# A change to a kernel

A Trainium2 kernel in Tile. Each change is traced through the code before it is run; then its result is given, and at the end why.

## The inputs

From the reference program:

~~~python
D_MODEL = 2048
BATCH = 1
SEQ = 256
DEPTH = 1
CHUNK = 64
N_MIXERS = 4
CONV_KERNEL = 31
LN_EPS = 1e-5
RWKV_HEAD_DIM = 64
RWKV_HEADS = D_MODEL // RWKV_HEAD_DIM
DECAY_LORA = 96
AAA_LORA = 96
GATE_LORA = 256
GN_EPS = 64e-5
SHORT_KERNEL = 3
FOX_HEAD_DIM = 128
FOX_HEADS = D_MODEL // FOX_HEAD_DIM
Q_BLOCK = 128
D_FF = 4 * D_MODEL
RMS_EPS = 1e-6
D_MIX = D_MODEL
D_POOL = D_MIX // 2
POOL_WINDOWS = (2, 4, 8, 16)
N_POOL_GROUPS = len(POOL_WINDOWS)
POOL_GROUP = D_POOL // N_POOL_GROUPS
D_ATTN = D_MIX - D_POOL
N_HEADS = 8
HEAD_DIM = D_ATTN // N_HEADS
IDX_HEADS = 16
IDX_DIM = 64
INDEXER_SCALE = (IDX_HEADS * IDX_DIM) ** -0.5
MAX_TOPK = 256
N_BUCKETS = 32
MAX_DISTANCE = 128
PEER_HEADS = 8
PEER_KEYS = 128
N_EXPERTS = PEER_KEYS * PEER_KEYS
PEER_QDIM = 256
PEER_HALF = PEER_QDIM // 2
PEER_TOPK = 16
PEER_CHUNK = 128
ALPHA = (2 * DEPTH) ** 0.25
BETA = (8 * DEPTH) ** -0.25
NEG_INF = -1e30
D_IN = sum(SPLIT_SIZES)
_drawn_inputs = setup_inputs
def setup_inputs(seed=0):
    out = dict(first_inputs(seed))
    for name, value in second_inputs(seed + 1).items():
        if name != "x":
            out[name + "_2"] = value
    return out
def setup_inputs(seed=0):
    import zlib
    import numpy as np
    out = dict(_drawn_inputs(seed))
    spreads = {}
    factors = {'norm1_g': 3.041,
     'cc_b_in': 3.117,
     'cc_ln_g': 2.944,
     'cc_ln_b': 3.298,
     'ln2_b_2': 2.79,
     'norm2_g': 3.358,
     'cc_dw_b': 3.354,
     'cc_b_out': 3.996}
    for name, (base, spread) in spreads.items():
        noise = np.random.default_rng([zlib.crc32(name.encode()), seed]).standard_normal(out[name].shape)
        drawn = base * np.exp(spread * noise) if base else spread * noise
        out[name] = __import__('jax').numpy.asarray(drawn.astype(out[name].dtype))
    for name, factor in factors.items():
        out[name] = (out[name] * factor).astype(out[name].dtype)
    return out
~~~

## The kernel

This version passes the check below. Parts that the changes do not touch are left out, as marked.

~~~python
import math
from contextlib import ExitStack, contextmanager
from functools import partial
import numpy as np
import concourse.bass as bass
import concourse.tile as tile
from concourse import mybir
from concourse._compat import with_exitstack
F32 = mybir.dt.float32
F32R = mybir.dt.float32r
BF16 = mybir.dt.bfloat16
U32 = mybir.dt.uint32
AF = mybir.ActivationFunctionType
OP = mybir.AluOpType
AX = mybir.AxisListType
T = 256
D = 2048
KT = 16
NEG = -1e30
GONE = -3e38
ALPHA = 2.0 ** 0.25
CAND = [(a, 16 // (a + 1)) for a in range(16)]
STARTS = [sum(n for _, n in CAND[:a]) for a in range(16)]
NCAND = sum(n for _, n in CAND)
NM = 4
NPOOL = {'X': 9, 'Y': 7, 0: 7, 1: 7, 15: 5}
NPE = {15: 12}
DIAG_AT = 13
EARLY = 1
NGX = 2
FINAL_POOL = 10
FINAL_ORDER = (0, 2, 10, 4, 6, 12, 8, 14)
FINAL_DVE = (8, 9)
APOOL = 2
WHOLE = (0, 1, 3, 5, 7, 9, 11, 13, 15)
PACE = (0, 0, 2, 6, 7, 7, 7, 7, 7, 7, 7, 7)
LO_GATE = (0, 1)
LO_FROM = 7
NORM_AT = (0.5, 1)
NDEF = 3
RANK_AT = ((3, 1), (3, 3), (4, 1), (4, 3), (5, 2), (6, 1), (7, 1))
LO_Q = (1, 0)
W_AT = ((2, 4, 6, 7), (1, 3, 5, 7))
SECOND_AT = (2, 2)
END_AT = (6, 1)
V_G1, V_G2, V_BIN, V_DWB, V_LNG, V_LNB, V_BOUT, V_FG, V_PS, V_L1G, V_L1B, V_L2G, V_L2B = \
    0, 16, 32, 64, 80, 96, 112, 128, 144, 152, 168, 184, 200
NV = 216
@with_exitstack
def tile_body(ctx: ExitStack, tc: tile.TileContext, xT, vec, dw, w_ccin, w_ccout, w_m1, w_m2,
              w_p, w_ki, pool_w, rel_bias, bucket, w_o, w_q, subk, w_u, w_v, out):
    nc = tc.nc
    PE, ACT, DVE, POOL = nc.tensor, nc.scalar, nc.vector, nc.gpsimd
    const = ctx.enter_context(tc.tile_pool(name="const", bufs=1))
    slots = ctx.enter_context(tc.tile_pool(name="slots", bufs=1))
    wpool = ctx.enter_context(tc.tile_pool(name="wpool", bufs=3))
    work = ctx.enter_context(tc.tile_pool(name="work", bufs=2))
    psum = ctx.enter_context(tc.tile_pool(name="psum", bufs=4, space=bass.MemoryType.PSUM))
    dram = ctx.enter_context(tc.tile_pool(name="dram", bufs=1, space=bass.MemoryType.DRAM))
    cur = [work]
    diag = {}
    @contextmanager
    def phase(name):
        with tc.tile_pool(name=name, bufs=2) as p:
            cur.append(p)
            yield p
            cur.pop()
    def slot(i, shape, dtype=F32, name="s"):
        return slots.tile(shape, dtype, name=f"{name}{i}", tag=f"S{i}", bufs=1)
    def pair(i, j):
        return [slot(i, [128, 8, 2, T], F32R, "A"), slot(j, [128, 8, 2, T], F32R, "A")]
    def aux(shape=None, name="aux"):
        return psum.tile(shape or [128, 512], F32, name=name, tag="aux", bufs=4)
    def bank():
        return psum.tile([128, 512], F32, name="mm", tag="mm", bufs=4)
    def wk(name, shape=None, dtype=F32, bufs=2, tag=None):
        return work.tile(shape or [128, T], dtype, name=name, tag=tag or name, bufs=bufs)
    def pk(name, shape=None, dtype=F32, bufs=2, tag=None):
        return cur[-1].tile(shape or [128, T], dtype, name=name, tag=tag or name, bufs=bufs)
    x = slot(0, [128, KT, T], name="x")
    raw0 = []
    for i in range(4):
        nc.sync.dma_start(x[:, 4 * i:4 * i + 4], xT[:, 4 * i:4 * i + 4])
        raw0.append(wpool.tile([128, 4, 256], F32, name="wraw", tag="wraw", bufs=5))
        nc.sync.dma_start(raw0[i], w_ccin[0, i])
    vc = const.tile([128, NV], F32, name="vc")
    nc.gpsimd.dma_start(vc, vec)
    dwt = const.tile([128, KT, 31], F32, name="dwt")
    nc.gpsimd.dma_start(dwt, dw)
    ones = const.tile([128, 128], F32, name="ones")
    POOL.memset(ones, 1.0)
    jp = const.tile([128, T], F32, name="jp")
    POOL.iota(jp, pattern=[[1, T]], base=0, channel_multiplier=-1, allow_small_or_imprecise_dtypes=True)
    ident = const.tile([128, 128], F32, name="ident")
    DVE.tensor_scalar(ident, jp[:, :128], 0.0, None, op0=OP.is_equal)
    iota = const.tile([128, 128], F32, name="iota")
    POOL.iota(iota, pattern=[[1, 128]], base=0, channel_multiplier=0, allow_small_or_imprecise_dtypes=True)
    def col(v, i):
        return vc[:, v + i:v + i + 1]
    def blk(b):
        return slice(128 * b, 128 * b + 128)
    def sub(eng, out_, a, b):
        return eng.tensor_tensor(out_, a, b, OP.subtract)
    lo_eng = [[DVE]]
    nchunk = [0]
    def split_w(src, n=256):
        raw = wpool.tile([128, 4, 256], F32, name="wraw", tag="wraw", bufs=5)
        nc.sync.dma_start(raw[:, :, :n] if n < 256 else raw, src)
        hi = wpool.tile([128, 4, 256], F32R, name="whi", tag="whi", bufs=4)
        lo = wpool.tile([128, 4, 256], F32R, name="wlo", tag="wlo", bufs=4)
        m = 128 if n < 256 else 256
        ACT.activation(hi[:, :, :m], raw[:, :, :m], AF.Copy)
        engs = lo_eng[0]
        sub(engs[nchunk[0] % len(engs)], lo[:, :, :m], raw[:, :, :m], hi[:, :, :m])
        nchunk[0] += 1
        return hi, lo, raw
    def mm3(ps, hi, lo, k, o, A, kt, fine=False):
        cs = blk(o)
        a = A[kt // 8][:, kt % 8]
        if fine:
            PE.matmul(ps[:, :T], hi[:, k, cs], a[:, 0], start=kt == 0, stop=False)
            PE.matmul(ps[:, :T], hi[:, k, cs], a[:, 1], start=False, stop=False)
        else:
            PE.matmul(ps, hi[:, k, cs], a, start=kt == 0, stop=False)
        PE.matmul(ps[:, :T], lo[:, k, cs], a[:, 0], start=False, stop=kt == KT - 1)
    def groups(srcs, A, evac, gis, fine=False, after=(), mid=None, mm=mm3):
        ps = [[bank(), bank()] for _ in gis]
        n = 0
        for c in range(4):
            w = []
            for s in srcs:
                with ExitStack() as behind:
                    if n > 2:
                        for i in after:
                            behind.enter_context(tc.issue_after(i.ins))
                    w.append(split_w(s[c]))
                n += 1
            if mid:
                mid(c)
            if c < 3:
                todo = [(i, o, k) for k in range(4) for i in range(len(gis)) for o in range(2)]
            else:
                todo = [(i, o, k) for i in range(len(gis)) for o in range(2) for k in range(4)]
            for j, (i, o, k) in enumerate(todo):
                if mid and 2 * j == len(todo):
                    mid(c + 0.5)
                mm(ps[i][o], w[i][0], w[i][1], k, o, A, 4 * c + k, fine)
        for i, g in enumerate(gis):
            for o in range(2):
                evac(2 * g + o, ps[i][o])
    def group(src, A, evac, gi, fine=False, mid=None):
        groups([src], A, evac, [gi], fine, mid=mid)
    def cross(ps, bias=None):
        c = wk("cross", bufs=3)
        if bias is None:
            ACT.activation(c, ps[:, T:], AF.Copy)
        else:
            ACT.activation(c, ps[:, T:], AF.Identity, bias=bias)
        return c
    def gathered(ps, dst, bias=None):
        c = cross(ps, bias)
        return DVE.tensor_tensor(dst, ps[:, :T], c, OP.add)
    def put_split(A, kt, src, eng=None):
        hi = A[kt // 8][:, kt % 8, 0]
        a = ACT.activation(hi, src, AF.Copy)
        return a, sub(eng or DVE, A[kt // 8][:, kt % 8, 1], src, hi)
    class Stat:
        def __init__(self, plain, n, two=False, late=2):
            self.two = two
            self.nlate = late
            self.kinds = (["s"] if plain else []) + ["q"]
            self.n = n
            self.acc = {}
            self.cnt = {k: 0 for k in self.kinds}
            self.late = {}
            self.ps = None
        def _add(self, k, ap):
            i = self.cnt[k]
            self.cnt[k] += 1
            if self.two:
                if i < 2:
                    self.acc[i] = ap
                else:
                    d = wk("acc" + "sq"[i % 2], bufs=1) if i < 4 else self.acc[i % 2]
                    if i % 2:
                        POOL.tensor_tensor(d, ap, self.acc[1], OP.add)
                    else:
                        DVE.tensor_tensor(d, ap, self.acc[0], OP.add)
                    self.acc[i % 2] = d
                if i == self.n - 1:
                    self.acc[k], self.late[k] = self.acc[0], [self.acc[1]]
            elif i >= self.n - self.nlate and i > 0:
                self.late.setdefault(k, []).append(ap)
            elif i == 0:
                self.acc[k] = ap
            else:
                d = wk("acc" + k, bufs=1) if i == 1 else self.acc[k]
                POOL.tensor_tensor(d, ap, self.acc[k], OP.add)
                self.acc[k] = d
        def add(self, ap, plain=True):
            if "s" in self.kinds and plain:
                self._add("s", ap)
            sq = wk("sq", bufs=4)
            ACT.activation(sq, ap, AF.Square)
            self._add("q", sq)
        def _sum(self, aps, last):
            seq = [(i * 2 + b, ap[k], b) for ap in aps for i, k in enumerate(self.kinds) for b in range(2)]
            for j, (c, ap, b) in enumerate(seq):
                PE.matmul(self.ps[:, c:c + 1], ap[:, blk(b)], ones[:, :1], start=self.ps_new,
                          stop=last and j == len(seq) - 1)
                self.ps_new = False
        def early(self, c=2):
            if c != 2:
                return
            self.ps = aux()
            self.ps_new = True
            self._sum([self.acc], False)
        def finish(self):
            late = [{k: v[j] for k, v in self.late.items()} for j in range(len(self.late.get("q", ())))]
            if self.ps is None:
                self.ps = aux()
                self.ps_new = True
                late.insert(0, self.acc)
            self._sum(late, True)
            return self.ps
    def small(name):
        return wk("t_" + name, [128, 2], bufs=2)
    def rsqrt2(v):
        s = small("sq")
        ACT.activation(s, v, AF.Sqrt)
        y = small("y")
        DVE.reciprocal(y, s)
        t = small("n")
        DVE.tensor_tensor(t, y, y, OP.mult)
        DVE.scalar_tensor_tensor(t, t, -0.5, v, op0=OP.mult, op1=OP.mult)
        r = small("r")
        DVE.scalar_tensor_tensor(r, t, 1.5, y, op0=OP.add, op1=OP.mult)
        return r
    def spread(ps, i, v):
        dg = wk("sq", [128, 2, 128], bufs=4)
        DVE.tensor_tensor(dg, ident[:, None, :].to_broadcast([128, 2, 128]),
                          v[:, :, None].to_broadcast([128, 2, 128]), OP.mult)
        PE.matmul(ps[:, 256 * i:256 * i + 256], ones, dg.rearrange("p b t -> p (b t)"), start=True, stop=True)
    def rms_scale(stat):
        ps = stat.finish()
        v = small("v")
        DVE.tensor_scalar(v, ps[:, :2], 1.0 / D, 1e-6, op0=OP.mult, op1=OP.add)
        return rsqrt2(v)
    class Layer:
        def __init__(self):
            self.st = Stat(True, KT)
            self.st.cnt["s"] = 0
            self.ps = None
            self.tiles = []
            self.nm = None
        def first(self, o, ap):
            self.tiles.append(ap)
            if o == NM - 1:
                self.ps = aux()
                for i, t in enumerate(self.tiles):
                    PE.matmul(self.ps[:, :T], ones, t, start=i == 0, stop=i == NM - 1)
                self.nm = wk("nm", bufs=1)
                ACT.activation(self.nm, self.ps[:, :T], AF.Copy, scale=-1.0 / (128 * NM))
                for t in self.tiles:
                    DVE.tensor_tensor(t, t, self.nm, OP.add)
                    self.st.add(t)
        def rest(self, ap, shifted=True):
            if not shifted:
                DVE.tensor_tensor(ap, ap, self.nm, OP.add)
            self.st.add(ap)
        def scales(self):
            ps = self.st.finish()
            m2 = small("m2")
            DVE.tensor_scalar(m2, ps[:, :2], 1.0 / D, None, op0=OP.mult)
            DVE.tensor_tensor(m2, m2, m2, OP.mult)
            v = small("v")
            DVE.tensor_scalar(v, ps[:, 2:4], 1.0 / D, 1e-5, op0=OP.mult, op1=OP.add)
            DVE.tensor_tensor(v, v, m2, OP.subtract)
            self.r = rsqrt2(v)
            self.sum = ps
        def spread(self):
            self.po = [aux(), aux()]
            spread(self.po[0], 0, self.r)
            dr = small("dr")
            DVE.scalar_tensor_tensor(dr, self.sum[:, :2], 1.0 / D, self.r, op0=OP.mult, op1=OP.mult)
            spread(self.po[1], 0, dr)
        def finish(self):
            self.scales()
            self.spread()
        def apply(self, ap, dst):
            DVE.tensor_tensor(dst, ap, self.po[0][:, :T], OP.mult)
            return DVE.tensor_tensor(dst, dst, self.po[1][:, :T], OP.subtract)
    gx = slot(7, [128, KT, T], name="gx")
    A = pair(1, 2)
    h = slot(6, [128, KT, T], name="h")
    conv = slot(3, [128, KT, T], name="conv")
    ln = Layer()
    lo_eng[0] = [POOL]
    def load_w(src):
        raw = wpool.tile([128, 4, 256], F32, name="wraw", tag="wraw", bufs=5)
        nc.sync.dma_start(raw, src)
        return raw
    def whole(raws, src, hold):
        for c in range(4):
            for k in range(4):
                kt = 4 * c + k
                for j in range(2):
                    PE.matmul(hold[j][:, :T], raws[c][:, k, blk(j)], src[:, kt], start=kt == 0, stop=kt == KT - 1)
    def halves(ws, hold):
        for c in range(4):
            hi, lo, _ = ws[c]
            for k in range(4):
                kt = 4 * c + k
                a = A[kt // 8][:, kt % 8]
                for j in range(2):
                    d = hold[j][:, :T]
                    PE.matmul(d, hi[:, k, blk(j)], a[:, 0], start=kt == 0, stop=False)
                    PE.matmul(d, hi[:, k, blk(j)], a[:, 1], start=False, stop=False)
                    PE.matmul(d, lo[:, k, blk(j)], a[:, 0], start=False, stop=kt == KT - 1)
    def ev_conv(o, ps, scale=None):
        sg = ring("sg", sgs)
        u = us[o % 3]
        val, gate = ps[0][:, :T], ps[1][:, :T]
        if scale is not None:
            DVE.tensor_tensor(sg, gate, scale, OP.mult)
            gate = sg
            v = ring("sg", sgs)
            DVE.tensor_tensor(v, val, scale, OP.mult)
            val = v
        ACT.activation(sg, gate, AF.Sigmoid, bias=col(V_BIN, 16 + o))
        DVE.scalar_tensor_tensor(u[:, 30:], val, col(V_BIN, o), sg, op0=OP.add, op1=OP.mult)
    def do_conv(o):
# ... lines 333 to 338 left out
        def w(k):
            return u[:, k:k + T], dwt[:, o, k:k + 1]
        p = None
        for k in range(npool):
# ... lines 343 to 347 left out
            else:
                ACT.activation(t, a, AF.Copy, scale=b)
                POOL.tensor_tensor(t, t, p, OP.add)
                p = t
        pe = None
# ... lines 353 to 382 left out
        if o >= NM:
            ln.rest(y, shifted=True)
    nr = slot(4, [128, KT, T], name="nr")
    nr = [nr[:, i] for i in range(KT)]
# ... lines 387 to 390 left out
    def ring(name, of):
        turn[name] += 1
        return of[turn[name] % len(of)]
    for u in us:
        POOL.memset(u[:, :30], 0.0)
    st = Stat(False, KT, two=True)
    for kt in range(KT):
        DVE.tensor_scalar(gx[:, kt], x[:, kt], col(V_G1, kt), None, op0=OP.mult)
# ... lines 399 to 412 left out
    for kt in range(KT):
        put_split(A, kt, h[:, kt], POOL if kt % 4 < APOOL else DVE)
    pre = raw7 = None
    for o in range(NGX, KT):
# ... lines 417 to 445 left out
    do_conv(KT - 1)
    lo_eng[0] = [POOL, DVE]
    ln.finish()
    A = pair(4, 5)
    behind = []
    for kt in range(KT):
# ... lines 452 to 461 left out
        fn(out=s)
        a, p = put_split(A, kt, s, POOL)
        if kt == 1:
            behind = [d, a, p]
    st = Stat(False, KT, late=0)
    A2 = pair(1, 2)
    def scaled_split(A, kt, src, g, eng=None):
        hi = A[kt // 8][:, kt % 8, 0]
        ACT.activation(hi, src, AF.Copy, scale=g)
        (eng or DVE).scalar_tensor_tensor(A[kt // 8][:, kt % 8, 1], src, g, hi, op0=OP.mult, op1=OP.subtract)
    def ev_ccout(o, ps):
        c = cross(ps, col(V_BOUT, o))
        DVE.tensor_tensor(x[:, o], ps[:, :T], x[:, o], OP.add)
        DVE.tensor_tensor(x[:, o], x[:, o], c, OP.add)
        scaled_split(A2, o, x[:, o], col(V_G2, o))
        st.add(x[:, o])
    groups([w_ccout[0], w_ccout[1]], A, ev_ccout, [0, 1], after=behind)
    lo_eng[0] = [DVE]
    for g in range(2, 8):
        group(w_ccout[g], A, ev_ccout, g)
    W = 384
    rb = slot(3, [128, 3, W], name="rb")
    nc.gpsimd.dma_start(rb[:32, 0, :8], rel_bias)
    nc.gpsimd.dma_start(rb[:32, 1], bucket)
    row8 = dram.tile([8, W], F32, name="row8")
    rows = dram.tile([128, 8 * W], F32, name="rows")
    ps = aux()
    PE.matmul(ps[:8, :W], rb[:32, 0, :8], rb[:32, 1], start=True, stop=True)
    ACT.activation(rb[:8, 2], ps[:8, :W], AF.Copy)
    nc.gpsimd.dma_start(row8[:, :], rb[:8, 2])
# ... lines 492 to 494 left out
    rB = wk("rB", bufs=1)
    def w1_pass(qt, mid=None):
        acts[qt] = pair(6, 7) if qt % 2 == 0 else pair(4, 5)
        def ev(o, ps):
            v = wk("nrm", bufs=3)
            gathered(ps, v)
            s = wk("sq", bufs=4)
            DVE.scalar_tensor_tensor(s, v, 0.0, v, op0=OP.max, op1=OP.mult)
            put_split(acts[qt], o, s)
        for g in range(8):
            group(w_m1[8 * qt + g], A2, ev, g, mid=mid if g == 0 else None)
    def w2_pass(qt, fin=None):
        def ev(o, ps):
            c = cross(ps)
            y = macc[:, o]
            if qt == 0:
                DVE.tensor_tensor(y, ps[:, :T], c, OP.add)
            else:
                DVE.tensor_tensor(y, ps[:, :T], y, OP.add)
                DVE.tensor_tensor(y, y, c, OP.add)
            if fin:
                fin(o, y)
        for g in range(8):
            group(w_m2[qt, g], acts[qt], ev, g)
    w1_pass(0)
    def scale2_mid(c):
        if c == 1:
            r = rms_scale(st)
            r2 = small("r2")
            DVE.tensor_tensor(r2, r, r, OP.mult)
            rps = aux()
            spread(rps, 0, r2)
            ACT.activation(rB, rps[:, :T], AF.Copy)
# ... lines 528 to 533 left out
    A = pair(1, 2)
    hf = slot(6, [128, KT, T], name="hf")
    st = Stat(False, KT, late=0)
    def fin(o, y):
        DVE.tensor_tensor(y, y, rB, OP.mult)
        DVE.tensor_tensor(x[:, o], x[:, o], y, OP.add)
        ACT.activation(hf[:, o], x[:, o], AF.Copy, scale=col(V_FG, o))
        put_split(A, o, hf[:, o])
        st.add(x[:, o])
# ... lines 543 to 546 left out
    rB = wk("rB", bufs=1)
    def to(dst):
        def ev(o, ps):
            d = dst[:, o]
            gathered(ps, d)
            DVE.tensor_tensor(d, d, rB, OP.mult)
        return ev
    rT = small("rT")
    def scale_mid(c):
        if c == 2:
            r = rms_scale(st)
            DVE.tensor_copy(rT, r)
            rps = aux()
            spread(rps, 0, r)
            ACT.activation(rB, rps[:, :T], AF.Copy)
    for g in range(4):
        group(w_p[16 + g], A, to(pl), g, mid=None if g else scale_mid)
    qiv = slot(7, [128, KT, T], name="qiv")
    qi, vt = qiv[:, :8], qiv[:, 8:].rearrange("p (b c) t -> p b (c t)", b=2)
    M0 = slot(4, [128, 8, 2, T], F32R, "M")
    def mixer(g):
        win = 2 << g
        rc = pk("rc", bufs=1)
        POOL.memset(rc, 1.0 / win)
        for t in range(win - 1):
            POOL.memset(rc[:, t:t + 1], 1.0 / (t + 1))
        pd = []
        for i in range(2):
            src = pl[:, 2 * g + i]
            a = pk("pa", [128, 16 + T], bufs=1)
            c = pk("pb", [128, 16 + T], bufs=1)
            POOL.memset(a[:, :16], 0.0)
            POOL.memset(c[:, :16], 0.0)
            ACT.activation(a[:, 16:], src, AF.Copy)
            now, nxt = a, c
# ... lines 582 to 597 left out
    with phase("pool"):
        for g in range(4):
            group(w_p[g], A, to(qi), g)
            mixer(g)
    bl = slot(0, [128, 2, 8, T], name="bl")
# ... lines 603 to 609 left out
    def y_split(o):
        if o % 7 == 0:
            n = min(7, KT - o)
            t = slot((3, 7, 0)[o // 7], [128, n, 516], F32R, "ys")
            for i, v in enumerate((V_L1G, V_L1B)):
# ... lines 615 to 622 left out
    def ev_o(o, ps):
# ... lines 624 to 639 left out
        if o == NM - 1:
            for kt in range(NM):
                y_split(kt)
            for kt in range(NM, KT):
                DVE.scalar_tensor_tensor(hf[:, kt], hf[:, kt], ALPHA, ln.nm, op0=OP.mult, op1=OP.add)
    def mix_first(mid):
        groups([w_o[0], w_o[1]], M, ev_o, [0, 1], mid=mid)
    with phase("attn"):
        ki = lg[:, 4]
# ... lines 649 to 661 left out
        for kt in range(KT):
            POOL.tensor_tensor(hf[:, kt], hf[:, kt], rB, OP.mult)
        scs = [index[:, 0], index[:, 1]]
        addm = [pk("am") for _ in range(2)]
        def index_heads(b, hp):
# ... lines 667 to 669 left out
            for s in range(2):
                pr = slice(64 * s, 64 * s + 64)
                PE.matmul(ps[s][:, :nk], qi[pr, hp, blk(b)], ki[pr, :nk], start=True, stop=True)
            for s in range(2):
                rl = pk("rl", tag="x2", bufs=2)
# ... lines 675 to 680 left out
        def select(b):
            nk = 128 * (b + 1)
            sc, am = scs[b], addm[b]
            cm = index[:, 2]
            DVE.tensor_scalar(cm[:, :nk], jp[:, :nk], 128.0 * b, NEG, op0=OP.is_gt, op1=OP.mult)
            DVE.tensor_tensor(sc[:, :nk], sc[:, :nk], cm[:, :nk], OP.add)
            for rnd in range(8):
                m8 = pk("m8", [128, 8])
                DVE.max(m8, sc[:, :nk])
                DVE.match_replace(sc[:, :nk], m8, sc[:, :nk], GONE)
            DVE.tensor_scalar(am[:, :nk], sc[:, :nk], -2e38, NEG, op0=OP.is_gt, op1=OP.mult)
            DVE.tensor_tensor(am[:, :nk], am[:, :nk], cm[:, :nk], OP.add)
        for g in range(4):
            group(w_p[4 + g], A, to(qT), g)
            index_heads(0, 2 * g)
            index_heads(0, 2 * g + 1)
        select(0)
        for g in range(4):
            group(w_p[8 + g], A, to(kT), g)
            index_heads(1, 2 * g)
            index_heads(1, 2 * g + 1)
        select(1)
        M1 = slot(5, [128, 8, 2, T], F32R, "M")
        M = [M0, M1]
        def group_tok(src, gi, mid):
            ps = [bank(), bank()]
            for c in range(4):
                hi, lo, _ = split_w(src[c])
                mid(c)
                for k in range(4):
                    kt = 4 * c + k
                    for b in range(2):
                        a = A[kt // 8][:, kt % 8]
                        PE.matmul(ps[b][:, :T], a[:, 0, blk(b)], hi[:, k], start=kt == 0, stop=False)
                        PE.matmul(ps[b][:, :T], a[:, 0, blk(b)], lo[:, k], start=False, stop=False)
                        PE.matmul(ps[b][:, :T], a[:, 1, blk(b)], hi[:, k], start=False, stop=kt == KT - 1)
            for b in range(2):
                ACT.activation(vt[:, b, 256 * gi:256 * gi + 256], ps[b][:, :T], AF.Copy, scale=rT[:, b:b + 1])
        def logits(b, hd):
            nk = 128 * (b + 1)
            ps = aux()
            PE.matmul(ps[:, :nk], qT[:, hd, blk(b)], kT[:, hd, :nk], start=True, stop=True)
            bm = pk("bm", tag="x1")
            POOL.tensor_tensor(bm[:, :nk], bias[:, hd, T - nk:], addm[b][:, :nk], OP.add)
            DVE.scalar_tensor_tensor(lg[:, hd, :nk], ps[:, :nk], 128.0 ** -0.5, bm[:, :nk], op0=OP.mult, op1=OP.add)
        def softmax(b, h0, h1):
# ... lines 727 to 738 left out
        def turn_p(b, hd):
            pt = aux([128, 2, 128])
            for j in range(b + 1):
                PE.transpose(pt[:, j], lg[:, hd, blk(j)], ident)
            pTs[b, hd] = pT = qi[:, 2 * (hd % 4) + b].rearrange("p (j t) -> p j t", j=2)
            ACT.activation(pT[:, :b + 1], pt[:, :b + 1], AF.Copy)
        def pv(b, hd):
            pT = pTs.pop((b, hd))
            po = aux()
            for j in range(b + 1):
                PE.matmul(po[:, :128], vt[:, j, blk(hd)], pT[:, j], start=j == 0, stop=j == b)
            hi = M1[:, hd, 0, blk(b)]
            o32 = wk("nrm", bufs=3)[:, :128]
            ACT.activation(o32, po[:, :128], AF.Copy)
            ACT.activation(hi, o32, AF.Copy)
            DVE.tensor_tensor(M1[:, hd, 1, blk(b)], o32, hi, OP.subtract)
# ... lines 755 to 763 left out
                    turn_p(1, hd)
                elif step == 4:
                    pv(1, hd)
            if step == 2:
                softmax(1, 2 * g, 2 * g + 2)
        def mid_tok(g):
            def mid(c):
                if g == 0:
                    logits(0, 2 * c)
                    logits(0, 2 * c + 1)
                else:
                    if c < 3:
                        heads(g - 1, c)
                    if c < 2 and g > 1:
                        heads(g - 2, 3 + c)
            return mid
        for g in range(4):
            group_tok(w_p[12 + g], g, mid_tok(g))
            if g == 0:
                softmax(0, 0, 8)
        def mid_o(c):
            if c == 0:
                heads(2, 3)
                heads(3, 0)
                heads(3, 1)
                heads(3, 2)
                heads(2, 4)
            if c == 1:
                heads(3, 3)
                heads(3, 4)
        mix_first(mid_o)
    route_pool = phase("route")
    route_pool.__enter__()
    skt = pk("skt", [128, 2, 128], bufs=1)
    nc.gpsimd.dma_start(skt, subk)
    for g in range(2, 8):
        if g == 7:
            lo_eng[0] = [DVE]
        group(w_o[g], M, ev_o, g, g == 7, ln.st.early if g == 7 else None)
    pq = slot(4, [128, KT, T], name="pq")
    def hck(ap):
        return ap.rearrange("p (h c k) -> p h c k", c=2, k=16)
    def hk(ap):
        return ap.rearrange("p (h k) -> p h k", k=16)
    def rank_head(hd):
        for b in range(2):
            ps = aux([128, 2, 128])
            for c in range(2):
                PE.matmul(ps[:, c], pq[:, 2 * hd + c, blk(b)], skt[:, c], start=True, stop=True)
            s = pk("s", [128, 2, 128], bufs=2)
            ACT.activation(s, ps, AF.Copy)
            v, ix = hck(zt(b, "v")), hck(zt(b, "ix").bitcast(U32))
            for c in range(2):
                v0, v1 = v[:, hd, c, :8], v[:, hd, c, 8:]
                DVE.max(v0, s[:, c])
                DVE.max_index(ix[:, hd, c, :8], v0, s[:, c])
                t = pk("tmr", [128, 128])
                DVE.match_replace(t, v0, s[:, c], GONE)
                DVE.max(v1, t)
                DVE.max_index(ix[:, hd, c, 8:], v1, t)
    def ev_q(o, ps):
        gathered(ps, pq[:, o])
    def mm_y(ps, hi, lo, k, o, A, kt, fine):
        t = ys[kt // 7][:, kt % 7]
        PE.matmul(ps[:, :260], hi[:, k, blk(o)], t[:, :260], start=kt == 0, stop=False)
        PE.matmul(ps[:, :T], hi[:, k, blk(o)], t[:, 260:], start=False, stop=False)
        PE.matmul(ps[:, :258], lo[:, k, blk(o)], t[:, :258], start=False, stop=kt == KT - 1)
    def ev_qy(o, ps):
        e = wk("t_e", [128, 4], bufs=4)
        ACT.activation(e, ps[:, T:260], AF.Copy)
        DVE.tensor_tensor(e[:, :2], e[:, :2], e[:, 2:], OP.add)
        DVE.tensor_scalar(e[:, :1], e[:, :1], -1.0, None, op0=OP.mult)
        v = wk("nrm", bufs=3)
        DVE.tensor_tensor(v, ps[:, :T], wide[0], OP.mult)
        DVE.scalar_tensor_tensor(v, wide[1], e[:, :1], v, op0=OP.mult, op1=OP.add)
        ACT.activation(pq[:, o], v, AF.Identity, bias=e[:, 1:2])
    def norm_mid(c):
        if c == NORM_AT[0]:
            ln.scales()
        if c == NORM_AT[1]:
            ln.spread()
            for i in range(2):
                w = wk(("nm", "accs")[i], bufs=1)
                ACT.activation(w, ln.po[i][:, :T], AF.Copy)
                wide.append(w)
    wide = []
    lo_eng[0] = [DVE, POOL]
    groups([w_q[0], w_q[1]], None, ev_qy, [0, 1], mid=norm_mid, mm=mm_y)
    for g in range(2, NDEF):
        groups([w_q[g]], None, ev_qy, [g], mm=mm_y)
    z1 = slot(3, [128, 2, 2048], name="z1")
    z2 = slot(7, [128, 2, 128, 16], name="z2")
    big = z2[:, 0]
    z2f = z2[:, 1].rearrange("p a b -> p (a b)")
    R = z2f[:, :768].rearrange("p (c t) -> p c t", c=3)
    lay = {}
    at = 0
    for n, w in (("v", 256), ("ixf", 256), ("best", 128), ("tr", 384), ("pf", 128), ("pa", 128), ("pb", 128),
                 ("ix", 256), ("pos", 128)):
        lay[n] = (at, w)
        at += w
    def zt(b, n):
        o, w = lay[n]
        return z1[:, b, o:o + w]
    st16 = z2f[:, 1424:1439]
    ln16 = z2f[:, 1440:1455]
    for j in range(1, 16):
        POOL.memset(st16[:, j - 1:j], float(STARTS[j]))
        POOL.memset(ln16[:, j - 1:j], float(CAND[j - 1][1]))
    H = pair(1, 2)
    for kt in range(KT):
        s = hf[:, kt]
        ln.apply(s, s)
        ACT.activation(s, s, AF.Identity, bias=col(V_L1B, kt), scale=col(V_L1G, kt))
        put_split(H, kt, s, DVE if kt % 3 == 0 else POOL)
    lo_eng[0] = [(POOL, DVE)[j] for j in LO_Q]
    for g in range(NDEF, 8):
        def mid(c):
            if (g, c) in RANK_AT:
                rank_head(RANK_AT.index((g, c)))
        group(w_q[g], H, ev_q, g, mid=mid)
    rank_head(7)
    route_pool.__exit__(None, None, None)
    def route(b):
        v, ixf = hck(zt(b, "v")), hck(zt(b, "ixf"))
        POOL.tensor_copy(zt(b, "ixf"), zt(b, "ix").bitcast(U32))
        cd = z2f[:, 1024:1024 + 8 * NCAND].rearrange("p (h c) -> p h c", h=8)
        for a in range(8):
            n = CAND[a][1]
            DVE.tensor_tensor(cd[:, :, STARTS[a]:STARTS[a] + n], v[:, :, 1, :n],
                              v[:, :, 0, a:a + 1].to_broadcast([128, 8, n]), OP.add)
        DVE.tensor_tensor(cd[:, :, STARTS[8]:], v[:, :, 0, 8:], v[:, :, 1, 0:1].to_broadcast([128, 8, 8]), OP.add)
        best = hk(zt(b, "best"))
        pos = hk(zt(b, "pos").bitcast(U32))
        for hd in range(8):
            t = pk("tmr2", [128, NCAND])
            DVE.max(best[:, hd, :8], cd[:, hd])
            DVE.max_index(pos[:, hd, :8], best[:, hd, :8], cd[:, hd])
            DVE.match_replace(t, best[:, hd, :8], cd[:, hd], GONE)
            DVE.max(best[:, hd, 8:], t)
            DVE.max_index(pos[:, hd, 8:], best[:, hd, 8:], t)
        pf, pa, pb = zt(b, "pf"), zt(b, "pa"), zt(b, "pb")
        tr = zt(b, "tr").rearrange("p (c r) -> p c r", c=3)
        DVE.tensor_copy(pf, zt(b, "pos").bitcast(U32))
        DVE.tensor_tensor(big[:, :, :15], pf[:, :, None].to_broadcast([128, 128, 15]),
                          st16[:, None, :].to_broadcast([128, 128, 15]), OP.is_ge)
        DVE.tensor_reduce(pa, big[:, :, :15], axis=AX.X, op=OP.add)
        DVE.tensor_tensor(big[:, :, :15], big[:, :, :15], ln16[:, None, :].to_broadcast([128, 128, 15]), OP.mult)
        DVE.tensor_reduce(pb, big[:, :, :15], axis=AX.X, op=OP.add)
        DVE.tensor_tensor(pb, pf, pb, OP.subtract)
        for c, p in ((0, pa), (1, pb)):
            DVE.tensor_tensor(big, p[:, :, None].to_broadcast([128, 128, 16]),
                              iota[:, None, :16].to_broadcast([128, 128, 16]), OP.is_equal)
            b4 = big.rearrange("p (h k) j -> p h k j", h=8)
            DVE.tensor_tensor(b4, b4, ixf[:, :, c, None, :].to_broadcast([128, 8, 16, 16]), OP.mult)
            DVE.tensor_reduce(tr[:, c], big, axis=AX.X, op=OP.add)
        g3 = hk(tr[:, 2])
        DVE.tensor_tensor(g3, best, best[:, :, 0:1].to_broadcast([128, 8, 16]), OP.subtract)
        ACT.activation(tr[:, 2], tr[:, 2], AF.Exp)
        sm = pk("sm", [128, 8])
        DVE.tensor_reduce(sm, g3, axis=AX.X, op=OP.add)
        DVE.reciprocal(sm, sm)
        DVE.tensor_tensor(g3, g3, sm[:, :, None].to_broadcast([128, 8, 16]), OP.mult)
    def route_end(b):
        tr = zt(b, "tr").rearrange("p (c r) -> p c r", c=3)
        ps = aux([128, 3, 128])
        for i in range(3):
            tc.keep_in_program_order(PE.transpose(ps[:, i], tr[:, i], ident))
        ACT.activation(R[:, :, blk(b)], ps, AF.Copy)
    Gd = dram.tile([8, 128, 128, 32], F32, name="Gd")
    wide4 = [128, 4, 128]
    spare = []
    gates = {}
    gs = []
    def gate_prep(n):
        if not spare:
            more = slot(3, [128, 8, 4, 128], name="hot")
            flat = big.rearrange("p a b -> p (a b)").rearrange("p (n a b) -> p n a b", n=4, a=4)
            spare.extend(flat[:, i] for i in range(4))
            spare.extend(more[:, i] for i in range(8))
        o1, o2 = spare[2 * (n % 6):2 * (n % 6) + 2]
        for i in range(4):
            t = slice(4 * n + i, 4 * n + i + 1)
            DVE.tensor_scalar(o1[:, i], iota, R[:, 0, t], R[:, 2, t], op0=OP.is_equal, op1=OP.mult)
            DVE.tensor_scalar(o2[:, i], iota, R[:, 1, t], None, op0=OP.is_equal)
        gates[n] = o1, o2
    def gate_fire(n):
        if n % 8 == 0:
            gs.append(slot(4 + n // 8 % 2, [128, 128, 32], name="gs"))
        o1, o2 = gates.pop(n)
        ps = aux(wide4)
        for i in range(4):
            PE.matmul(ps[:, i], o1[:, i], o2[:, i], start=True, stop=True)
        t = 4 * (n % 8)
        ACT.activation(gs[-1][:, :, t:t + 4].rearrange("p c t -> p t c"), ps, AF.Copy)
        if n % 8 == 7:
            nc.gpsimd.dma_start(Gd[n // 8], gs[-1])
    act, wts, acc = {}, {}, []
    ASLOT = [6, 0, 3]
    lnf = Layer()
    def u_group(b, g, mid=None):
        if g == 0:
            act[b] = slot(ASLOT[b % 3], [128, KT, T], name="act")
        def ev(o, ps):
            v = wk("nrm", bufs=3)
            last[0] = gathered(ps, v)
            ACT.activation(act[b][:, o], v, AF.Gelu)
        group(w_u[8 * b + g], H, ev, g, mid=mid)
    gts = {}
    last = [None]
    def g_load(b, q):
        gt = pk("gt", [128, 8, 4, 32], bufs=1)
        nc.gpsimd.dma_start(gt, Gd[:, :, 16 * b + 4 * q:16 * b + 4 * q + 4].rearrange("c p j t -> p c j t"))
        gts[b, q] = gt
    def w_make(b, q):
        if q == 0:
            wts[b] = pair(1, 2) if b == 6 else pair(4, 5)
        gt = gts.pop((b, q))
        for i in range(4):
            o = 4 * q + i
            w = wk("sq", bufs=4)
            with tc.issue_after(last[0].ins):
                DVE.tensor_tensor(w.rearrange("p (c t) -> p c t", c=8),
                                  act[b][:, o].rearrange("p (c t) -> p c t", c=8), gt[:, :, i], OP.mult)
            put_split(wts[b], o, w)
        if (b, q) != (7, 3):
            g_load(b + (q == 3), (q + 1) % 4)
    def v_group(b, g):
        if b == 0 and g == 0:
            acc.append(slot(7, [128, KT, T], name="acc"))
        def ev(o, ps):
            z = acc[0][:, o]
            if b == 7 and o >= KT - 2:
                DVE.tensor_tensor(z, ps[:, :T], z, OP.add)
                lnf.rest(z)
                return
            c = cross(ps)
            if b == 0:
                DVE.tensor_tensor(z, ps[:, :T], c, OP.add)
                for i in range(2):
                    DVE.scalar_tensor_tensor(z, H[o // 8][:, o % 8, i], ALPHA, z, op0=OP.mult, op1=OP.add)
            else:
                DVE.tensor_tensor(z, ps[:, :T], z, OP.add)
                last[0] = DVE.tensor_tensor(z, z, c, OP.add)
            if b == 7:
                lnf.first(o, z) if o < NM else lnf.rest(z)
                if o == NM - 1:
                    for kt in range(NM, KT):
                        POOL.tensor_tensor(acc[0][:, kt], acc[0][:, kt], lnf.nm, OP.add)
        group(w_v[b, g], wts[b], ev, g, b == 7 and g == 7, lnf.st.early if b == 7 and g == 7 else None)
    with phase("gate"):
        lo_eng[0] = [POOL]
        def second(c):
            if c == SECOND_AT[1]:
                route_end(0)
                route(1)
        route(0)
        u_group(0, 0)
        for g in range(1, 4):
            u_group(0, g, second if g == SECOND_AT[0] else None)
        made = [0, 0]
        ripe = [0]
        for i in range(4, 16):
            if i == LO_FROM:
                lo_eng[0] = [(POOL, DVE)[j] for j in LO_GATE]
            goal = PACE[i - 4]
            def mid(c, base=made[0], goal=goal, i=i):
                if (i, c) == END_AT:
                    route_end(1)
                to = base + goal * (c + 1) // 4
                while made[1] < ripe[0]:
                    gate_fire(made[1])
                    made[1] += 1
                ripe[0] = made[0]
                while made[0] < to:
                    gate_prep(made[0])
                    made[0] += 1
            u_group(i // 8, i % 8, mid)
        while made[1] < made[0]:
            gate_fire(made[1])
            made[1] += 1
    lo_eng[0] = [DVE]
    with phase("out"):
        g_load(0, 0)
        for i in range(6):
            for g in range(8):
                u_group(i + 2, g)
                if g in W_AT[min(i, 1)]:
                    w_make(i, W_AT[min(i, 1)].index(g))
            if i < 5:
                for g in range(8):
                    v_group(i, g)
        for i in range(5, 8):
            for g in range(8):
                v_group(i, g)
                if i < 7 and g % 2 == 1:
                    w_make(i + 1, g // 2)
    z = acc[0]
    lnf.finish()
    wide = [wk("nm", bufs=1), wk("accs", bufs=1)]
    for i in range(2):
        ACT.activation(wide[i], lnf.po[i][:, :T], AF.Copy)
    for kt in FINAL_ORDER:
        y = z[:, kt:kt + 2]
        eng = DVE if kt < FINAL_POOL else POOL
        for w, op in zip(wide, (OP.mult, OP.subtract)):
            tc.keep_in_program_order(eng.tensor_tensor(y, y, w[:, None].to_broadcast([128, 2, T]), op))
        for k in (kt, kt + 1):
            if k in FINAL_DVE:
                DVE.tensor_scalar(z[:, k], z[:, k], col(V_L2G, k), col(V_L2B, k), op0=OP.mult, op1=OP.add)
            else:
                tc.keep_in_program_order(
                    ACT.activation(z[:, k], z[:, k], AF.Identity, bias=col(V_L2B, k), scale=col(V_L2G, k)))
        nc.sync.dma_start(out[:, kt:kt + 2], y)
def rows_skew(rows, W):
    a = rows[:, :]
    return bass.AP(tensor=a.tensor, offset=a.offset + 127, ap=[[8 * W - 1, 128], [W, 8], [1, T]])
def bcast_rows(row8, W):
    a = row8[:, :]
    return bass.AP(tensor=a.tensor, offset=a.offset, ap=[[0, 128], [1, 8 * W]])
def bucket_const():
    W = 384
    d = np.maximum(255 - np.arange(W), 0)
    dm = np.maximum(d, 1).astype(np.float32)
    large = 16 + (np.log(dm / np.float32(16)) / np.float32(math.log(8.0)) * np.float32(16)).astype(np.int32)
    bkt = np.where(d < 16, d, np.minimum(large, 31))
    return (np.arange(32)[:, None] == bkt[None, :]).astype(np.float32)
def lay_out(inp):
    c = np.ascontiguousarray
    def wk(w):
        K, N = w.shape
        return c(w.reshape(K // 512, 4, 128, N // 256, 256).transpose(3, 0, 2, 1, 4))
    def cols(v):
        return np.asarray(v).reshape(-1, 128).T
    a = {k: np.asarray(v) for k, v in inp.items()}
    o = {}
    o["xT"] = c(a["x"][0].T.reshape(16, 128, 256).transpose(1, 0, 2))
    o["vec"] = c(np.concatenate([cols(v) for v in (
        a["norm1_g"], a["norm2_g"], a["cc_b_in"], a["cc_dw_b"], a["cc_ln_g"], a["cc_ln_b"], a["cc_b_out"],
        a["final_g"], a["pool_scale_2"], a["ln1_g_2"], a["ln1_b_2"], a["ln2_g_2"], a["ln2_b_2"])], axis=1))
    o["dw"] = c(a["cc_dw"][0].reshape(31, 16, 128).transpose(2, 1, 0))
    w = a["cc_w_in"][0].reshape(2048, 2, 16, 128).transpose(0, 2, 1, 3).reshape(2048, 4096)
    o["w_ccin"] = wk(w)
    o["w_ccout"] = wk(a["cc_w_out"][0])
    o["w_m1"] = wk(a["mlp_w1"][0])
    o["w_m2"] = c(a["mlp_w2"][0].reshape(4, 4, 4, 128, 8, 256).transpose(0, 4, 1, 3, 2, 5))
    w = a["w_in_2"][0]
    o["w_p"] = wk(np.concatenate([w[:, 4096:5120], w[:, 1024:4096], w[:, :1024]], axis=1))
    ki = w[:, 5120:5184]
    w = np.concatenate([ki] + [w[:, 5184:]] * 4, axis=1)
    o["w_ki"] = c(w.reshape(4, 4, 128, 128).transpose(0, 2, 1, 3))
    o["pool_w"] = c(a["pool_w_2"][0].reshape(4, 2, 128, 256).transpose(2, 0, 1, 3))
    o["rel_bias"] = a["rel_bias_2"]
    o["bucket"] = bucket_const()
    o["w_o"] = wk(a["w_out_2"][0])
    o["w_q"] = wk(a["peer_wq_2"][0])
    o["subk"] = c(a["peer_subkeys_2"][0].transpose(2, 0, 1))
    o["w_u"] = c(a["peer_u_2"][0].reshape(128, 64, 2, 4, 4, 128).transpose(1, 3, 5, 4, 2, 0)
                 .reshape(64, 4, 128, 4, 256))
    o["w_v"] = c(a["peer_v_2"][0].reshape(128, 8, 4, 4, 8, 256).transpose(1, 4, 2, 0, 3, 5))
    return o
ORDER = ["xT", "vec", "dw", "w_ccin", "w_ccout", "w_m1", "w_m2", "w_p", "w_ki", "pool_w", "rel_bias",
         "bucket", "w_o", "w_q", "subk", "w_u", "w_v"]
def kernel(**inputs):
    import concourse.bacc as _bacc
    from concourse.bass_utils import run_bass_kernel_spmd as _run
    nc = _bacc.Bacc("TRN2", target_bir_lowering=False, num_devices=1)
    arrays = lay_out(inputs)
    args = [nc.dram_tensor(n, arrays[n].shape, mybir.dt.from_np(arrays[n].dtype), kind="ExternalInput").ap()
            for n in ORDER]
    args.append(nc.dram_tensor("out", (128, KT, T), F32, kind="ExternalOutput").ap())
    with tile.TileContext(nc) as tc:
        tile_body(tc, *args)
    r = _run(nc, [arrays], core_ids=[0])
    o = np.asarray(r.results[0]["out"])
    return np.ascontiguousarray(o.transpose(1, 0, 2).reshape(2048, 256).T)[None]
~~~

## The check

Each version is built for the chip and then run in the instruction-level simulator with its race detector on. The run must end, and the outputs must be finite and agree with the reference within bounds. A version can fail by a data race, a semaphore race, a deadlock, NaN or inf, wrong values, a read of memory that it has not written, or a refusal by the build. The simulator fills memory that was never written with NaN and refuses most reads of bytes that still belong to an earlier tile. Tile gives a tile its slot at its first write; tiles of one tag take their slots in the order in which the code first writes them, while other ready work may be reordered; a deadlock over slots is found when the kernel is built.

## Change 1, to the kernel above

~~~diff
--- before.py
+++ after.py
@@ -33,16 +33,14 @@
 FINAL_DVE = (8, 9)
 APOOL = 2
 WHOLE = (0, 1, 3, 5, 7, 9, 11, 13, 15)
-PACE = (0, 0, 2, 6, 7, 7, 7, 7, 7, 7, 7, 7)
-LO_GATE = (0, 1)
-LO_FROM = 7
+PACE = (0, 0, 0, 0, 0, 0, 0, 4, 7, 7, 7, 8, 8, 8, 8, 7)
+LO_FROM = 8
 NORM_AT = (0.5, 1)
 NDEF = 3
 RANK_AT = ((3, 1), (3, 3), (4, 1), (4, 3), (5, 2), (6, 1), (7, 1))
 LO_Q = (1, 0)
 W_AT = ((2, 4, 6, 7), (1, 3, 5, 7))
-SECOND_AT = (2, 2)
-END_AT = (6, 1)
+END_AT = ((4, 1), (8, 1))
 V_G1, V_G2, V_BIN, V_DWB, V_LNG, V_LNB, V_BOUT, V_FG, V_PS, V_L1G, V_L1B, V_L2G, V_L2B = \
     0, 16, 32, 64, 80, 96, 112, 128, 144, 152, 168, 184, 200
 NV = 216
@@ -961,14 +959,17 @@
     act, wts, acc = {}, {}, []
     ASLOT = [6, 0, 3]
     lnf = Layer()
-    def u_group(b, g, mid=None):
+    def u_group(b, g, mid=None, fine=False):
         if g == 0:
             act[b] = slot(ASLOT[b % 3], [128, KT, T], name="act")
         def ev(o, ps):
+            if fine:
+                ACT.activation(act[b][:, o], ps[:, :T], AF.Gelu)
+                return
             v = wk("nrm", bufs=3)
             last[0] = gathered(ps, v)
             ACT.activation(act[b][:, o], v, AF.Gelu)
-        group(w_u[8 * b + g], H, ev, g, mid=mid)
+        group(w_u[8 * b + g], H, ev, g, fine, mid=mid)
     gts = {}
     last = [None]
     def g_load(b, q):
@@ -1013,24 +1014,18 @@
         group(w_v[b, g], wts[b], ev, g, b == 7 and g == 7, lnf.st.early if b == 7 and g == 7 else None)
     with phase("gate"):
         lo_eng[0] = [POOL]
-        def second(c):
-            if c == SECOND_AT[1]:
-                route_end(0)
-                route(1)
         route(0)
-        u_group(0, 0)
-        for g in range(1, 4):
-            u_group(0, g, second if g == SECOND_AT[0] else None)
+        route(1)
         made = [0, 0]
         ripe = [0]
-        for i in range(4, 16):
+        for i in range(16):
             if i == LO_FROM:
-                lo_eng[0] = [(POOL, DVE)[j] for j in LO_GATE]
-            goal = PACE[i - 4]
-            def mid(c, base=made[0], goal=goal, i=i):
-                if (i, c) == END_AT:
-                    route_end(1)
-                to = base + goal * (c + 1) // 4
+                lo_eng[0] = [DVE]
+            def mid(c, base=made[0], i=i):
+                for b in range(2):
+                    if (i, c) == END_AT[b]:
+                        route_end(b)
+                to = base + PACE[i] * min(c + 1, 4) // 4
                 while made[1] < ripe[0]:
                     gate_fire(made[1])
                     made[1] += 1
@@ -1038,7 +1033,7 @@
                 while made[0] < to:
                     gate_prep(made[0])
                     made[0] += 1
-            u_group(i // 8, i % 8, mid)
+            u_group(i // 8, i % 8, mid, True)
         while made[1] < made[0]:
             gate_fire(made[1])
             made[1] += 1
~~~

### Trace

1. Hunks in order.
 - Constants: `PACE` becomes 16 entries indexed from `i = 0`; `LO_GATE` and `SECOND_AT` go; `LO_FROM` becomes 8; `END_AT` becomes `((4, 1), (8, 1))`.
 - `u_group` gains `fine`, which changes the matmuls into the `mm` banks and makes ACT read `ps[:, :T]` directly, skipping `nrm` and `cross`.
 - Gate phase: `second` goes and `route(1)` follows `route(0)` at once. Both `route_end` calls move into `mid`. The loop covers `i = 0..15`, lo parts go to `[DVE]` from `i = 8`, and `to` uses `min(c + 1, 4)`. Touched: `z1` (tag S3), `z2` (S7), `R`, `hot` (S3), `gs` (S4, S5), and the `aux` tag with 4 bufs.
 - `u_group(i // 8, i % 8, mid, True)`: every gate-phase group is fine.

2. Do any removed names survive? `LO_GATE` was read only by `lo_eng[0] = [(POOL, DVE)[j] for j in LO_GATE]`, and `SECOND_AT` only inside `second` and its call. All three lines go. `END_AT[b]` now yields pairs and is compared with `(i, c)`, which is legal. Closed.

3. Is the fine path complete? `mm3` with `fine` issues hi·a0 with `start=kt == 0`, then hi·a1, then lo·a0 with `stop=kt == KT - 1`, all into `ps[:, :T]`. The first matmul of a bank clears the bits, and the rest accumulate in those 256 columns. The Trainium skill's PSUM page has a group opened by one `first_mm` matmul adding afterwards. The two halves `o` use separate `bank()` tiles. At the end `ps[:, :T]` holds hi·hi + hi·lo + lo·hi, the same sum that `gathered` made from two halves. ACT reads PSUM and writes SBUF fp32, which is legal. Columns `T:` are neither written nor read. Closed.

4. Is `last[0]` set when `w_make` uses it? Fine groups return before `last[0] = gathered(ps, v)`. The first `w_make` is in phase "out" with `i = 0`, after `u_group(2, 1)` or a later group without `fine`, and those set it. `with tc.issue_after(last[0].ins)` then has an object. Closed.

5. Do the counts fit? `PACE` sums to 4+7+7+7+8+8+8+8+7 = 64, which is the number of gates for 256 tokens at 4 each. `mid` is called with c = 0, 0.5, 1, 1.5, 2, 2.5, 3, 3.5. With goal 8 and c = 3.5, `min` gives 4, so `to = base + 8`, not 9. `to` may be a float, used only in a comparison. At the end of `i = 15`, `made[0] = 64`; `gate_fire` runs n = 0..63 and `Gd[n // 8]` ends at 7. Closed.

6. Does running `route(1)` before `route_end(0)` lose data? `tr` is `zt(b, "tr")` inside `z1[:, b]`, so each block has its own columns. `cd` is z2f columns 1024..1423 (NCAND = 50, 8·50 = 400), and `st16` starts at 1424. `R` takes columns 0..767 of z2f, which `route` never writes. `big` is reused by `route(1)` after block 0 has reduced out of it. Block 0's `tr` survives to `i = 4`. Closed.

7. Are `R` columns ready for each `gate_prep`? Running totals after each `i`: 7 → 4, 8 → 11, 9 → 18, 10 → 25, 11 → 33. Gates 0..31 read tokens 0..127, written by `route_end(0)` at `(4, 1)`. Gate 32 is prepared in `i = 11`, after `route_end(1)` at `(8, 1)`. The data dependence through `R` is satisfied. Closed for `R`.

8. Which memory do the one-hots use, and who still needs it? The first `gate_prep` runs `more = slot(3, [128, 8, 4, 128], name="hot")`, tag S3 with `bufs=1`. The tile holding S3 at that time is `z1 = slot(3, [128, 2, 2048], name="z1")`. `spare` lists four pieces of `big` first, then eight of `more`. With `o1, o2 = spare[2 * (n % 6):...]`, n = 0 uses pieces 0 and 1, n = 1 uses 2 and 3 (all in `big`), and n = 2 uses 4 and 5, the first write to `hot`. So `hot` takes S3 at `gate_prep(2)`.

9. When is `gate_prep(2)`? In `i = 7`, base 0, goal 4: c = 0 → `to` 1; 0.5 → 1; 1 → 2; 1.5 → 2; 2 → 3; 2.5 → 3; 3 → 4. So `gate_prep(2)` is traced at `(7, 2)`. `route_end(1)`, which reads `zt(1, "tr")` in `z1`, is traced at `(8, 1)`, four `mid` calls after `(7, 3)`. Before the change, `END_AT` was (6, 1) and gate 2 came in `i = 7`, so `z1` was finished first. The order is now reversed.

10. Can the scheduler pull `route_end(1)` forward to break this? A release of `z1` depends on all its accessors, including the three transposes of `route_end(1)`. `gate_prep(2)` therefore cannot start until they have run. Their inputs are ready after `route(1)`, so the question is whether anything ties them behind gate 2. `ps = aux([128, 3, 128])` in `route_end` has tag `aux`, and tiles of a tag are first written in code order. The `aux` tiles before it in code include those of `gate_fire`.

11. Which fires precede it? At `(7, 2)` the fire loop runs up to the old `ripe`, then `ripe` becomes 2, and prep 2 makes `made[0] = 3`. At `(7, 2.5)` nothing fires and `ripe` becomes 3. At `(7, 3)` `gate_fire(2)` is traced: `ps = aux(wide4)`, then `PE.matmul(ps[:, i], o1[:, i], o2[:, i], ...)`, with `o1, o2` in `hot`. So gate 2's `aux` tile must be first written before the `aux` tile of `route_end(1)`.

12. The cycle is: `hot`'s first write waits for the release of `z1`; that release waits for the `route_end(1)` transposes; their `aux` tile waits its turn behind `gate_fire(2)`'s `aux` tile; `gate_fire(2)`'s matmul reads `hot`. Four `aux` bufs do not help, since the constraint is order of first write, not a lack of banks. `tc.keep_in_program_order(PE.transpose(...))` offers no escape either. No wait in this cycle can be met on any schedule.

13. Remaining places. `gs` at n = 0 takes S4 (`pq`, last read in `rank_head`) and at n = 8 takes S5 (`M1`, last read by the `w_o` groups); both are finished earlier. `act[1]` takes S0 at `i = 8`, after the norm and `ys` uses. `act[2]` takes S3 only in phase "out". `big` pieces are written from `(7, 0)`, after `route(1)`. These close.

14. Weighing: values, indices, PSUM accumulation and operand rules hold as far as the printed lines show. One fault remains: S3 is requested for `hot` at `(7, 2)` while `z1` is still owed a read at `(8, 1)` that the `aux` order places behind a consumer of `hot`. It is certain on every schedule and is met in slot allocation while building. The forecast is a deadlock found by the build.

Verdict before the run: it deadlocks (chance of passing: 4 in 100).

### Result

The version deadlocked.

~~~text
DeadlockException: Deadlock detected!
Tile hot3_16078 (needed by I-16168, InstTensorScalarPtr from kernel.py::945) is waiting for a slot of tag 'S3' of pool 'slots' (bufs=1); all of that tag's slots are held by z13_14173.
Tile nrm_18307 (needed by I-18310, InstTensorTensor from kernel.py::160) is waiting for a slot of tag 'nrm' (without tag= or offset=, a tile's tag is its name) of pool 'work' (bufs=3); all of that tag's slots are held by nrm_18202, nrm_18207, nrm_18302.
Tile mm_18433 (needed by I-18442, InstMatmult from kernel.py::122) is waiting for a slot of tag 'mm' (without tag= or offset=, a tile's tag is its name) of pool 'psum' (bufs=4); all of that tag's slots are held by mm_18213, mm_18312, mm_18313, mm_18432.
Tile whi_18536 (needed by I-18538, InstActivation from kernel.py::110) is waiting for a slot of tag 'whi' (without tag= or offset=, a tile's tag is its name) of pool 'wpool' (bufs=4); all of that tag's slots are held by whi_18436, whi_18458, whi_18480, whi_18502.
Tile wraw_18674 (needed by I-18675, InstDMACopy from kernel.py::106) is waiting for a slot of tag 'wraw' (without tag= or offset=, a tile's tag is its name) of pool 'wpool' (bufs=5); all of that tag's slots are held by wraw_18534, wraw_18556, wraw_18578, wraw_18600, wraw_18652.
Tile cross_18523 (needed by I-18524, InstActivation from kernel.py::154) is waiting for a slot of tag 'cross' (without tag= or offset=, a tile's tag is its name) of pool 'work' (bufs=3); all of that tag's slots are held by cross_18308, cross_18403, cross_18408.
If the tiles on a line above must be live at the same time, raise bufs= for their tag or give some of them another tag.
  line 1130, in kernel: with tile.TileContext(nc) as tc:
~~~

## Trying a fix

Step 12 found this cycle: `hot3_16078` waits for S3, held by `z13_14173`, because `route_end(1)` at `(8, 1)` sits behind `gate_fire(2)`. A repair must put that last read of `z1` before any gate; `(6, 1)` does, keeping the new `PACE`.

~~~diff
--- before.py
+++ after.py
@@ -41,5 +41,5 @@
 LO_Q = (1, 0)
 W_AT = ((2, 4, 6, 7), (1, 3, 5, 7))
-END_AT = ((4, 1), (8, 1))
+END_AT = ((4, 1), (6, 1))
 V_G1, V_G2, V_BIN, V_DWB, V_LNG, V_LNB, V_BOUT, V_FG, V_PS, V_L1G, V_L1B, V_L2G, V_L2B = \
     0, 16, 32, 64, 80, 96, 112, 128, 144, 152, 168, 184, 200
~~~

At `(6, 1)` no gate has been prepared or fired, so the `aux` tile of `route_end(1)` precedes every gate's tile, and `z1` can be released before `gate_prep(2)` writes `hot`. `R` is also complete before gate 32. The 64 gates stay as paced. The transposes now queue on PE earlier and wait for `route(1)`, which needs nothing from the later groups. A remaining risk is a second slot fault in phase "out" that the first one hid. Chance of passing: 91 in 100.

The patched version passed the check.

The run confirms that moving `route_end(1)` to `(6, 1)` cures the fault for the check; the patched version was not run on a chip. "before any gate" is stricter than needed: the read has to precede the `aux` tile of `gate_fire(2)`, so `(7, 0)` would also do by the printed order. The patch gives up the change's later place for block 1's transposes, and adds more distance than needed.

## Why change 1 failed

The deciding rule is the check's own: tiles of one tag are first written in the order in which the code writes them. With `bufs=1`, the old tile's last reader therefore cannot sit behind a consumer of the new tile in another tag's order. Before the change, `END_AT = (6, 1)` put that reader ahead of gate 2, which was prepared at `(7, 0)`.

On a chip. The build stops while the instructions are being ordered, so no program exists and nothing reaches a chip.

The trace in hindsight. Steps 8 to 12 decided it, and the places that steps 9 and 11 count agree with `PACE[7] = 4`. The message confirms the `S3` pair; the `aux` link rests on the check's rule and is not named by the message. Step 1 is loose where it says that both `route_end` calls move into `mid`: `route_end(1)` was already there, and only its place changes. The workings of `tc.keep_in_program_order` are not printed. By its name it may itself hold the transposes behind the matmuls of `gate_fire(2)`, a second tie that neither the message nor the patch tells apart from the `aux` order. The fine matmuls of step 3 and the order of `route(1)` before `route_end(0)` in step 6 stand in the patched version, so its pass bears them out in the simulator.

To carry over. When a change moves the last reader of a single-buffered tile, compare its place in code with the first write of the next tile of that tag, and check whether anything, such as the order of first writes in another tag, holds that reader behind a consumer of the new tile.
